# Two-layer network block: windowed attention, delta-rule recurrence, gated convolution and MLPs

A Trainium2 kernel in raw Bass, and a series of changes to it. Each change is traced through the code, then its result is given.

The kernel streams 143 weight blocks in order through two `raw` buffers: SP loads block `n + 2` into `raw[n % 2]` once `mod_used` or `split_ready` says that block `n` has been consumed. For projection blocks the ScalarE writes a rounded copy, the Pool writes the remainder, and the PE multiplies both parts. The modulation blocks 19 to 58 are consumed by the Pool inside the `Fori` over `PAIRS`, where five turns of two blocks are multiplied by `cs`, summed into `msum`, and reduced by the PE with a column of ones. The same loop runs the chunked recurrence for one pair of heads on PE, ScalarE, VectorE and, for some products and sums, the Pool. Explicit semaphores order the engines, and the semaphores of a phase are cleared by `clear_then_block`, while `raw_loaded` and `mod_used` count over the whole run.

## The inputs

The reference program's inputs, by name, type and shape:

~~~text
x: float32 [1, 512, 1024]
c: float32 [1, 1024]
ctx: float32 [1, 256, 1024]
c_ctx: float32 [1024]
mod_w: float32 [2, 1024, 6144]
mod_b: float32 [2, 6144]
norm_g: float32 [2, 4, 1024]
mlp_w1: float32 [2, 1024, 4096]
mlp_w2: float32 [2, 4096, 1024]
ab_w_in: float32 [1, 1024, 2688]
ab_w_out: float32 [1, 1024, 1024]
att_sink: float32 [1, 8]
rwkv_mu: float32 [1, 1920]
rwkv_w0: float32 [1, 2, 512]
rwkv_w2: float32 [1, 2, 64, 512]
rwkv_a0: float32 [1, 2, 512]
rwkv_a2: float32 [1, 2, 64, 512]
rwkv_g2: float32 [1, 128, 512]
rwkv_kk: float32 [1, 512]
rwkv_ka: float32 [1, 512]
rwkv_rk: float32 [1, 8, 64]
rwkv_ln_w: float32 [1, 512]
rwkv_ln_b: float32 [1, 512]
conv_w_in: float32 [1, 1024, 3072]
conv_w: float32 [1, 3, 1024]
conv_w_out: float32 [1, 1024, 1024]
~~~

## The kernel

This version passes the check below. Parts that the changes do not touch are left out, as marked.

~~~python
_PRM = [("modb0", 48), ("modb1", 48), ("g00", 8), ("g01", 8), ("g02", 8), ("g03", 8), ("g10", 8), ("g11", 8),
        ("g12", 8), ("g13", 8), ("mu", 15), ("w0", 8), ("a0", 8), ("kk", 4), ("ka", 4), ("rk", 4), ("lnw", 4),
        ("lnb", 4), ("cw", 24), ("sink", 8), ("c", 16)]
_CST = [("ident", 128), ("ones", 128), ("onesh", 128), ("scan", 768), ("upper", 64), ("upper_eq", 64), ("lower", 64),
        ("lvl1", 64), ("lvl1t", 64), ("eye64", 64), ("lvl", 5 * 64)]
_CSA = [("rot", 128), ("sel", 512), ("cos", 512), ("sin", 512), ("band_lo", 128), ("band_hi", 128)]
def _columns(table):
    at, out = 0, {}
    for name, n in table:
        out[name] = (at, n)
        at += n
    return out, at
def _constants(np, T, C, table):
    f = np.float32
    r, c = np.arange(128)[:, None], np.arange(128)[None, :]
    out = {"ident": r == c, "ones": np.ones((128, 128)), "onesh": r // 64 == c // 64}
    rot = np.where((c % 32 < 16) & (r == c + 16), -1.0, 0.0) + np.where((c % 32 >= 16) & (r == c - 16), 1.0, 0.0)
    out["rot"] = rot
    sel = []
    for kv in range(2):
        s = (r == kv * 64 + c % 64).astype(f)
        sel += [s, rot @ s]
# ... lines 23 to 39 left out
def build(nc, A):
# ... lines 41 to 44 left out
    ALU, ACT, AX = mybir.AluOpType, mybir.ActivationFunctionType, mybir.AxisListType
    MUL, ADD, SUB, MAX, MIN = ALU.mult, ALU.add, ALU.subtract, ALU.max, ALU.min
    P = 128
    T = A["x"].shape[2]
    C = A["ctx"].shape[2]
    KT = A["x"].shape[1]
    N = C + T
    D = KT * P
    EPS, GN_EPS = 1e-6, 64e-5
    DECAY = 0.6065306597126334
    HD = 64
    PAIRS = 4
    Q = 64
    G = 2 * N // P
    GD = N // P
    GC = C // P
    NBLK = A["w"].shape[0]
    S_MOD0A, S_IN, S_MOD, S_OUT, S_MLP0, S_CIN, S_COUT, S_MLP1 = 0, 8, 19, 59, 63, 95, 107, 111
    assert NBLK == S_MLP1 + 32
    prm_at, NPRM = _columns(_PRM)
# ... lines 65 to 71 left out
    def sb(stack, name, shape, dt=F32):
        return stack.enter_context(nc.sbuf_tensor(own(name), shape, dt))
    def sems(stack, *names):
        return [stack.enter_context(nc.semaphore(own(n))) for n in names]
    class Chain:
        def __init__(self, eng, sem):
            self.eng, self.sem, self.n = eng, sem, 0
        def __call__(self, ins):
            self.n += 1
            ins.then_inc(self.sem, 1)
            self.eng.wait_ge(self.sem, self.n)
    cst = sb(top, "cst", [P, NCST])
    prm = sb(top, "prm", [P, NPRM])
    x = sb(top, "xres", [P, KT, T])
    yb = sb(top, "yb", [P, KT, T])
    raw = [sb(top, f"raw{s}", [P, KT, 256]) for s in range(2)]
    mod0 = sb(top, "mod0", [P, 16, 2])
    mod = sb(top, "mod", [P, 96])
    cs = sb(top, "cs", [P, KT, 2])
    nsc = sb(top, "nsc", [P, 4, KT])
    small = sb(top, "small", [P, 64])
    psum = [top.enter_context(nc.psum_tensor(f"bank{i}", [P, 1024], F32)) for i in range(4)]
    def bank(i, lo=0, hi=512):
        return psum[i // 2][:, (i % 2) * 512 + lo:(i % 2) * 512 + hi]
    def K(name, lo=0, hi=None):
        a, n = cst_at[name]
        return cst[:, a + lo:a + (n if hi is None else hi)]
    def KA(name):
        a, n = csa_at[name]
        return csa[:, a:a + n]
    def R(name, lo=0, hi=None):
        a, n = prm_at[name]
        return prm[:, a + lo:a + (n if hi is None else hi)]
    raw_loaded = sems(top, "raw_loaded0", "raw_loaded1")
    hi_ready = sems(top, "hi_ready0", "hi_ready1")
    split_ready = sems(top, "split_ready0", "split_ready1")
    mod_used = sems(top, "mod_used0", "mod_used1")
    tile_done = [sems(top, f"tile_done{s}0", f"tile_done{s}1") for s in range(2)]
    tile_free = [sems(top, f"tile_free{s}0", f"tile_free{s}1") for s in range(2)]
    def is_mod(n):
        return n < S_IN or S_MOD <= n < S_OUT
    def nth(n):
        return sum(is_mod(m) == is_mod(n) for m in range(n % 2, n + 1, 2))
    def clear(stack_sems):
        with nc.Block() as block:
            @block.gpsimd
            def _(pool):
                for s in stack_sems:
                    pool.sem_clear(s)
    def sp_load(sp, n, up=0):
        sp.dma_start(raw[n % 2][:].rearrange("p k m -> p (k m)"), A["w"][n + up]).then_inc(raw_loaded[n % 2], 16)
    def sp_next(sp, n, up=0):
        if is_mod(n):
            sp.wait_ge(mod_used[n % 2], nth(n) + up // 2)
        else:
            sp.wait_ge(split_ready[n % 2], nth(n) + up // 2)
        sp_load(sp, n + 2, up)
    def act_hi(act, n, W, up=0):
        act.wait_ge(raw_loaded[n % 2], 16 * (n // 2 + 1) + 8 * up)
        if nth(n) > 1:
            act.wait_ge(tile_done[n % 2][1], nth(n) - 1 + up // 2)
        nc.scalar.activation(W[0][n % 2][:], raw[n % 2][:], ACT.Copy).then_inc(hi_ready[n % 2], 1)
    def pool_lo(pool, n, W, up=0):
        pool.wait_ge(hi_ready[n % 2], nth(n) + up // 2)
        nc.gpsimd.tensor_tensor(W[1][n % 2][:], raw[n % 2][:], W[0][n % 2][:].bitcast(F32), SUB)\
            .then_inc(split_ready[n % 2], 1)
    def pe_block(pe, n, W, H, up=0, tiles=2, parts=((0, None),), ready=None, start_k=0):
# ... lines 139 to 152 left out
    def clear_then_block(stack_sems):
        clear(stack_sems)
        return nc.Block()
# ... lines 156 to 168 left out
    W = [[sb(proj, f"w{i}{s}", [P, KT, 256], F32R) for s in range(2)] for i in range(2)]
    with ExitStack() as st:
# ... lines 171 to 173 left out
        S = sems(st, "const_in", "x_in", "csig", "cs_ready", "mod_done", "mod_ready", "sq_ready", "sq_used",
                 "ssum_done", "root_ready", "rst_ready", "hf_ready", "hs_ready", "hhi_ready", "hf_used", "dve_chain",
                 "csa_in")
        (const_in, x_in, csig, cs_ready, mod_done, mod_ready, sq_ready, sq_used, ssum_done, root_ready,
         rst_ready, hf_ready, hs_ready, hhi_ready, hf_used, dve_chain, csa_in) = S
        with nc.Block() as block:
            @block.sync
            def _(sp):
                sp.dma_start(prm[:], A["prm"]).then_inc(const_in, 16)
                sp_load(sp, 0)
                sp_load(sp, 1)
                with sp.Fori(0, S_IN // 2) as turn:
                    n = 2 * turn
                    for s in range(2):
                        sp_next(sp, s, n)
                sp.wait_ge(csa_in, 16)
            @block.scalar
            def _(act):
                act.dma_start(x[:], A["x"]).then_inc(x_in, 16)
                act.dma_start(ctxT, A["ctx"]).then_inc(x_in, 16)
                act.dma_start(cst[:], A["cst"]).then_inc(x_in, 16)
                act.dma_start(csa[:], A["csa"]).then_inc(csa_in, 16)
                act.wait_ge(const_in, 16)
                nc.scalar.activation(cs[:].rearrange("p k c -> p (k c)"), R("c"), ACT.Sigmoid).then_inc(csig, 1)
                act.wait_ge(x_in, 48)
                for k in range(KT):
# ... lines 200 to 219 left out
            def _(pe):
# ... lines 221 to 227 left out
                for n in range(S_IN):
                    pe.wait_ge(raw_loaded[n % 2], 16 * (n // 2 + 1))
                    for m in range(2):
                        for k in range(KT):
                            last = nc.tensor.matmul(bank(0, 4 * n + 2 * m, 4 * n + 2 * m + 2),
                                                    raw[n % 2][:, k, m * P:(m + 1) * P], cs[:, k, :],
                                                    start=k == 0, stop=k == KT - 1)
                    last.then_inc(mod_used[n % 2], 1)
            @block.vector
            def _(dve):
# ... lines 238 to 244 left out
                for s in range(2):
                    dve.wait_ge(mod_used[s], S_IN // 2)
                link(nc.vector.tensor_tensor(mod0[:], bank(0, 0, 32).rearrange("p (m c) -> p m c", c=2),
                                             R("modb0", 0, 16).unsqueeze(2).to_broadcast([P, 16, 2]), ADD))
# ... lines 249 to 259 left out
            def _(pool):
                for k in range(KT):
                    pool.wait_ge(hhi_ready, k + 1)
                    nc.gpsimd.tensor_tensor(hT[1][:, k], hf[k % 2], hT[0][:, k].bitcast(F32), SUB)\
                        .then_inc(hf_used, 1)
    with ExitStack() as st:
# ... lines 266 to 268 left out
        S = sems(st, "mus_ready", "pad_ready", "pad_used", "base_ready", "mixed", "dve_chain")
# ... lines 270 to 273 left out
        NB = S_MOD - S_IN
# ... lines 275 to 277 left out
        with clear_then_block(S) as block:
            @block.sync
            def _(sp):
                sp_next(sp, S_IN)
                with sp.Fori(0, (NB - 1) // 2) as turn:
                    up = 2 * turn
                    for j in range(2):
                        sp_next(sp, S_IN + 1 + j, up)
            @block.tensor
            def _(pe):
                b = lambda s, m: 2 * (2 * s + m)
                bc = lambda s, m: 2 * (2 * s + m) + 1
                both = ((b, (C, N)), (bc, (0, C)))
                for n in range(S_IN, S_IN + 2):
                    pe_block(pe, n, W, hT, parts=both[:1])
                with pe.Fori(0, (NB - 3) // 2) as turn:
                    up = 2 * turn
                    for j in range(2):
                        pe_block(pe, S_IN + 2 + j, W, hT, up=up, parts=both)
                pe_block(pe, S_MOD - 1, W, hT, tiles=1, parts=both[:1])
                pe.sem_inc(tile_done[(S_MOD - 1) % 2][1], 1)
            @block.gpsimd
            def _(pool):
                pool_lo(pool, S_IN, W)
                with pool.Fori(0, (NB - 1) // 2) as turn:
                    up = 2 * turn
                    for j in range(2):
                        pool_lo(pool, S_IN + 1 + j, W, up)
            @block.scalar
            def _(act):
                act_hi(act, S_IN, W)
                act_hi(act, S_IN + 1, W)
                for n in range(S_IN, S_MOD):
                    for m in range(2):
                        t = 2 * (n - S_IN) + m
                        if t > 20:
                            act.sem_inc(tile_free[n % 2][1], 1)
                            continue
                        act.wait_ge(tile_done[n % 2][m], nth(n))
# ... lines 317 to 334 left out
                        i.then_inc(tile_free[n % 2][m], 1)
                    if n + 2 < S_MOD:
                        act_hi(act, n + 2, W)
                act.wait_ge(mixed, 15)
# ... lines 339 to 341 left out
            def _(dve):
                link = Chain(dve, dve_chain)
                for i in range(2):
                    nc.vector.memset(pad[i][:], 0.0)
                nc.vector.tensor_scalar(mus[:, 1, :], R("mu"), 0.5, None, MUL)
                link(nc.vector.tensor_scalar(mus[:, 0, :], R("mu"), -1.0, 1.0, MUL, ADD))
                dve.sem_inc(mus_ready, 1)
                for j in range(15):
                    n, m = S_IN + (j + 6) // 2, j % 2
                    d, first = dest[j + 6]
                    segs = ((0, C), (C, N))[first > 0:]
                    dve.wait_ge(pad_ready, j + 1)
                    a = segs[0][0] + (2 if first else 0)
                    link(nc.vector.tensor_tensor(nb[j % 2][:, a:N + 2], pad[j % 2][:, a:N + 2],
                                                 pad[j % 2][:, a + 2:N + 4], ADD))
                    dve.sem_inc(pad_used, 1)
                    dve.wait_ge(tile_free[n % 2][m], nth(n))
                    for lo, hi in segs:
                        o = 2 * (lo > 0)
                        i = nc.vector.scalar_tensor_tensor(d[:, lo - first:hi - first], nb[j % 2][:, o + lo:o + hi],
                                                           mus[:, 1, j:j + 1], d[:, lo - first:hi - first], MUL, ADD)
                    i.then_inc(mixed, 1)
    proj.close()
    vtok = sb(att_in, "vtok", [P, GD, P])
    with ExitStack() as st:
        sq = [sb(st, f"ksq{i}", [P, N]) for i in range(2)]
        nrm = sb(st, "knorm", [P, PAIRS, N])
        S = sems(st, "ksq_ready", "knorm_sum", "knorm_used", "knorm_ready", "vt_done", "dve_chain")
        ksq_ready, knorm_sum, knorm_used, knorm_ready, vt_done, dve_chain = S
        with clear_then_block(S) as block:
            @block.tensor
            def _(pe):
                for g in range(GD):
                    last = nc.tensor.transpose(psum[3][:, g * P:(g + 1) * P], kvT[:, 1, g * P:(g + 1) * P], K("ident"))
                last.then_inc(vt_done, 1)
                for p in range(PAIRS):
                    pe.wait_ge(ksq_ready, p + 1)
                    if p >= 2:
                        pe.wait_ge(knorm_used, p - 1)
                    for lo, hi in ((0, 512), (512, N)):
                        last = nc.tensor.matmul(psum[1 + p % 2][:, lo:hi], K("onesh"), sq[p % 2][:, lo:hi],
                                                start=True, stop=True)
                    last.then_inc(knorm_sum, 1)
            @block.scalar
            def _(act):
                for p in range(PAIRS):
                    act.wait_ge(knorm_sum, p + 1)
                    nc.scalar.activation(nrm[:, p, :], psum[1 + p % 2][:, 0:N], ACT.Sqrt).then_inc(knorm_used, 1)
                act.wait_ge(vt_done, 1)
                nc.scalar.activation(vtok[:].rearrange("p g c -> p (g c)"), psum[3][:, 0:N], ACT.Copy)
            @block.vector
            def _(dve):
                link = Chain(dve, dve_chain)
                for p in range(PAIRS):
                    if p >= 2:
                        dve.wait_ge(knorm_sum, p - 1)
                    nc.vector.tensor_scalar(kkT[:, p, :], kT[:, p, :], R("kk", p, p + 1), None, MUL)
                    link(nc.vector.tensor_scalar(sq[p % 2][:], kT[:, p, :], R("kk", p, p + 1), None, MUL))
                    nc.vector.tensor_tensor(sq[p % 2][:], sq[p % 2][:], sq[p % 2][:], MUL).then_inc(ksq_ready, 1)
                for p in range(PAIRS):
                    dve.wait_ge(knorm_used, p + 1)
                    link(nc.vector.tensor_scalar(nrm[:, p, :], nrm[:, p, :], 1e-12, None, MAX))
                    link(nc.vector.reciprocal(nrm[:, p, :], nrm[:, p, :]))
                    link(nc.vector.tensor_tensor(kkT[:, p, :], kkT[:, p, :], nrm[:, p, :], MUL))
    NQ = T // P
    with ExitStack() as st:
# ... lines 408 to 415 left out
        S = sems(st, "sel_ready", "kd_done", "q_done", "rot_used", "kd_ready", "q_ready", "vs_ready", "s_done",
                 "max_ready", "exp_ready", "p_ready", "pt_done", "pt_ready", "o_done", "att_ready", "dve_chain",
                 "sink_ready")
        (sel_ready, kd_done, q_done, rot_used, kd_ready, q_ready, vs_ready, s_done, max_ready, exp_ready, p_ready,
         pt_done, pt_ready, o_done, att_ready, dve_chain, sink_ready) = S
        units = [(i, b, h) for i in range(2) for b in range(NQ) for h in range(2)]
        def keys(b):
            return [j for j in (b - 1, b, b + 1) if 0 <= j < NQ]
        with nc.Fori(0, 2) as kv:
            with clear_then_block(S) as block:
                @block.scalar
                def _(act):
                    nc.scalar.activation(selS[:].rearrange("p a c -> p (a c)"),
                                         csa[:, bass.ds(csa_at["sel"][0] + kv * 256, 256)], ACT.Copy)\
                        .then_inc(sel_ready, 1)
                    nc.scalar.activation(vS[:], vtok[:, :, bass.ds(kv * HD, HD)], ACT.Copy).then_inc(vs_ready, 1)
                    act.wait_ge(kd_done, 1)
                    nc.scalar.activation(kd[:, 0:C], psum[0][:, 0:C], ACT.Copy).then_inc(sel_ready, 1)
                    def transposed(u):
                        i, b, h = units[u]
                        w = (2 + len(keys(b))) * P
                        act.wait_ge(pt_done, u + 1)
                        if u >= 2:
                            act.wait_ge(o_done, u - 1)
                        nc.scalar.activation(pt[u % 2][:, 0:w], psum[2][:, 0:w], ACT.Copy).then_inc(pt_ready, 1)
                    for u, (i, b, h) in enumerate(units):
                        w = (2 + len(keys(b))) * P
                        act.wait_ge(max_ready, u + 1)
                        if u >= 2:
                            act.wait_ge(pt_done, u - 1)
                        nc.scalar.activation(pr[u % 2][:, 0:w], psum[u % 2][:, 0:w], ACT.Exp,
                                             bias=stat[u % 2][:, 1:2], scale=HD ** -0.5,
                                             accum_out=stat[u % 2][:, 2:3])
# ... lines 449 to 564 left out
    NCH = 2 * N // Q
    ND = N // Q
    TURNS = (S_OUT - S_MOD) // PAIRS // 2
    LVL = 5
# ... lines 569 to 571 left out
    AR = sb(drw, "AR", [P, G, 2, P])
    bt = sb(drw, "bt", [P, 2, N])
    kt = sb(drw, "kt", [P, 2, N])
    PC = sb(drw, "PC", [P, NCH])
    def chunked(ap):
        return ap.rearrange("p (n t) -> p n t", t=Q)
    def tiled(ap):
        return ap.rearrange("p (g t) -> p g t", t=P)
    with nc.Fori(0, PAIRS) as p:
        with ExitStack() as st:
# ... lines 582 to 585 left out
            S = sems(st, "lw_in", "lora_done", "sig_ready", "cum_ready", "exc_ready", "exp_ready", "kp_ready",
# ... lines 587 to 589 left out
            with clear_then_block(S) as block:
                @block.sync
                def _(sp):
                    sp.dma_start(lws[:], A["lw"][p]).then_inc(lw_in, 16)
                @block.tensor
                def _(pe):
                    pe.wait_ge(lw_in, 16)
                    for kind in range(2):
                        for d in range(2):
                            r = slice(d * HD, (d + 1) * HD)
                            for lo, hi in ((0, 512), (512, N)):
                                last = nc.tensor.matmul(psum[2 * kind + d][:, lo:hi], lws[r, kind, :],
                                                        lora[r, kind, lo:hi], start=True, stop=True)
                            last.then_inc(lora_done, 1)
                    pe.wait_ge(bsum_in, 1)
                    pe.wait_ge(sig_ready, 4)
                    nc.tensor.matmul(bank(0), K("onesh"), bb[:, 0, 0:T], start=True, stop=True).then_inc(bsum_done, 1)
# ... lines 607 to 626 left out
                def _(pool):
                    pool.wait_ge(sig_ready, 4)
                    for d in range(2):
                        i = nc.gpsimd.tensor_tensor(bb[:, d, :], kkT[:, p, :], al[:, d, :], MUL)
                    i.then_inc(bb_ready, 1)
                    pool.wait_ge(cum_ready, 1)
                    nc.gpsimd.tensor_tensor(sg[:], cum[:], sg[:], SUB).then_inc(exc_ready, 1)
                @block.vector
                def _(dve):
                    link = Chain(dve, dve_chain)
                    dve.wait_ge(sig_ready, 2)
                    nc.vector.tensor_tensor_scan(cum[:, 0, :], K("scan"), sg[:, 0, :], 0.0, MUL, ADD)
                    nc.vector.tensor_tensor_scan(cum[:, 1, :][:, ::-1], K("scan"), sg[:, 1, :][:, ::-1], 0.0, MUL,
                                                 ADD).then_inc(cum_ready, 1)
                    ka = prm[:, bass.ds(prm_at["ka"][0] + p, 1)]
                    link(nc.vector.tensor_scalar(oka[:], ka, -1.0, 1.0, MUL, ADD))
                    dve.wait_ge(sig_ready, 4)
# ... lines 644 to 664 left out
                    link(nc.vector.scalar_tensor_tensor(bb[:, 0, 0:T], bb[:, 1, 0:T],
                                                        prm[:, bass.ds(prm_at["rk"][0] + p, 1)], rT[:, p, :], MUL, MUL))
                    dve.sem_inc(bsum_in, 1)
                    dve.wait_ge(exp_ready, 3)
                    for d, n0, n1, rd in ((0, 0, GD, lambda ap: ap[:, 0:N]),
                                          (1, GD, GD + GC, lambda ap: ap[:, 0:C][:, ::-1]),
                                          (1, GD + GC, G, lambda ap: ap[:, C:N][:, ::-1])):
                        nc.vector.scalar_tensor_tensor(AR[:, n0:n1, 0, :], tiled(rd(kkS[:])), -1.0,
                                                       tiled(rd(Pv[:, d, :])), MUL, MUL)
                    dve.wait_ge(bsum_done, 1)
                    nc.vector.tensor_tensor(vT[:, p, C:N], bank(0), vT[:, p, C:N], MUL)
        with ExitStack() as st:
            att_, btt, ktt, vtt = (sb(st, n, [P, G, P]) for n in ("at_tok", "b_tok", "k_tok", "v_tok"))
            LT, X, XT, W1, MT = (sb(st, n, [P, 2 * G, Q]) for n in ("LT", "X", "XT", "W1", "MT"))
            RBT, RKT = (sb(st, n, [P, 4 * (GD - GC), Q]) for n in ("RBT", "RKT"))
            yS = sb(st, "yS", [P, T])
            Z = sb(st, "Z", [P, 2, ND + 1, Q])
            F, E, GP, U = LT, X, MT, W1
            S = sems(st, "t_done", "t_ready", "pb_done", "pk_done", "l_done", "pb_used", "pk_used", "l_used",
                     "xt0_ready", "x_ready", "w_done", "w_ready", "xx_done", "me_done", "me_ready", "fg_done", "fg_ready",
                     "u_done", "u_ready", "zp_done", "z_ready", "y_done", "dve_chain", "pool_chain", "mprod_ready",
                     "mod_done")
            (t_done, t_ready, pb_done, pk_done, l_done, pb_used, pk_used, l_used, xt0_ready, x_ready, w_done, w_ready,
             xx_done, me_done, me_ready, fg_done, fg_ready, u_done, u_ready, zp_done, z_ready, y_done, dve_chain,
             pool_chain, mprod_ready, mod_done) = S
            msum = [t[:].rearrange("p d n -> p (d n)") for t in (kt, vs)]
            NBT = 3
            def half(i):
                return slice(i * Q, (i + 1) * Q)
            def is_lat(g):
                return g % GD >= GC
            def lat(k):
                return k - 2 * GC * (1 + k // (2 * GD))
            def lat_blocks(b):
                ks = [2 * g + h for g in range(4 * b, 4 * b + 4) for h in range(2) if is_lat(g)]
                return ks[0], ks[-1] + 1
            def units(b):
                return [(g, h, c) for g in range(4 * b, 4 * b + 4) for h in range(2) for c in range(2)]
            def cols(i, b):
                return bank(i).rearrange("p (k j) -> p k j", j=Q)
# ... lines 705 to 710 left out
            with clear_then_block(S) as block:
                @block.sync
                def _(sp):
                    with sp.Fori(0, TURNS) as t:
                        for s in range(2):
                            n = S_MOD + s
                            sp.wait_ge(mod_used[n % 2], TURNS * p + t + nth(n))
                            sp_load(sp, n + 2, 2 * TURNS * p + 2 * t)
                @block.tensor
                def _(pe):
                    for b in range(NBT):
# ... lines 722 to 731 left out
                        for kk_, (src, tile, done, used) in enumerate(((bt, 2, pb_done, pb_used),
# ... lines 733 to 735 left out
                            for g, h, c in units(b):
                                at = 512 * h + (g - 4 * b) * P
                                w = 2 if is_lat(g) else 1
                                t0 = (g % GD) * P + c * Q
                                last = nc.tensor.matmul(psum[tile][half(c), at:at + w * Q],
                                                        src[half(h), g // GD, t0:t0 + Q], AR[half(h), g, 0:w, half(c)],
                                                        start=True, stop=True)
# ... lines 743 to 821 left out
                    for s in range(ND):
                        pe.wait_ge(z_ready, s + 1)
                        for d in range(2):
                            n = ND * d + s
                            for h in range(2):
                                at = (2 * (s % 2) + d) * Q
                                last = nc.tensor.matmul(bank(6 + h, at, at + Q)[half(n % 2)], E[half(h), n, :],
                                                        Z[half(h), d, s, :], start=True, stop=True)
                        last.then_inc(u_done, 1)
                        if s >= C // Q:
                            state_out(s)
                        pe.wait_ge(u_ready, s + 1)
                        for d in range(2):
                            n = ND * d + s
                            g, c = n // 2, n % 2
                            for h in range(2):
                                last = nc.tensor.matmul(bank(s % 2, d * Q, (d + 1) * Q)[half(h)],
                                                        btt[half(c), g, h * Q:(h + 1) * Q], U[half(c), 2 * g + h, :],
                                                        start=True, stop=True)
                        last.then_inc(zp_done, 1)
                        if s >= C // Q:
                            last = own_out(s)
                    last.then_inc(y_done, 1)
                    for s in range(2):
                        pe.wait_ge(mod_used[s], TURNS * p + (S_IN // 2 + TURNS))
                    pe.wait_ge(z_ready, ND + 1)
                    for t in range(TURNS):
                        for s in range(2):
                            for m in range(2):
                                at = 4 * t + 2 * s + m
                                last = nc.tensor.matmul(bank(0, at, at + 1),
                                                        msum[s][:, 256 * t + m * P:256 * t + (m + 1) * P],
                                                        K("ones", 0, 1), start=True, stop=True)
                    last.then_inc(mod_done, 1)
                @block.scalar
                def _(act):
                    for b in range(NBT):
                        act.wait_ge(t_done, b + 1)
                        for i, dst in enumerate((att_, btt, ktt, vtt)):
                            j = nc.scalar.activation(dst[:, 4 * b:4 * b + 4, :],
                                                     bank(i).rearrange("p (g c) -> p g c", c=P), ACT.Copy)
                        j.then_inc(t_ready, 1)
                    for b in range(NBT):
                        act.wait_ge(me_done, b + 1)
                        nc.scalar.activation(F[:, 8 * b:8 * b + 8, :], cols(2 * b, b), ACT.Copy)
                        for c in range(2):
                            i = nc.scalar.activation(of_chunks(E, b)[:, :, c, :],
                                                     chunk_bank(b, c).rearrange("p (g j) -> p g j", j=Q), ACT.Copy)
                        i.then_inc(me_ready, 1)
                @block.gpsimd
                def _(pool):
                    for b in range(NBT):
                        k = slice(8 * b, 8 * b + 8)
                        pool.wait_ge(pb_used, b + 1)
                        nc.gpsimd.tensor_tensor(XT[:, k, :], LT[:, k, :],
                                                K("lvl1t").unsqueeze(1).to_broadcast([P, 8, Q]), MUL)\
                            .then_inc(pool_chain, 1)
                        pool.wait_ge(pool_chain, b + 1)
                        nc.gpsimd.tensor_tensor(XT[:, k, :], XT[:, k, :],
                                                K("eye64").unsqueeze(1).to_broadcast([P, 8, Q]), ADD)\
                            .then_inc(xt0_ready, 1)
                    pool.wait_ge(pk_done, NBT)
                    with pool.Fori(0, TURNS) as t:
                        for s in range(2):
                            n = S_MOD + s
                            r = raw[n % 2]
                            pool.wait_ge(raw_loaded[n % 2], 16 * TURNS * p + 16 * t + 16 * (n // 2 + 1))
                            nc.gpsimd.tensor_tensor(r[:], r[:], cs[:, :, 0].unsqueeze(2).to_broadcast([P, KT, 256]),
                                                    MUL).then_inc(mprod_ready, 1)
                            for i, w in enumerate((4, 2)):
                                pool.wait_ge(mprod_ready, 6 * t + (3 * s + i + 1))
                                nc.gpsimd.tensor_tensor(r[:, 0:w, :], r[:, 0:w, :], r[:, w:2 * w, :], ADD)\
                                    .then_inc(mprod_ready, 1)
                            pool.wait_ge(mprod_ready, 6 * t + (3 * s + 3))
                            nc.gpsimd.tensor_tensor(msum[s][:, bass.ds(256 * t, 256)], r[:, 0, :], r[:, 1, :], ADD)\
                                .then_inc(mod_used[n % 2], 1)
                @block.vector
                def _(dve):
                    link = Chain(dve, dve_chain)
                    def wide(name, n, lo=0, hi=None):
                        return K(name, lo, hi).unsqueeze(1).to_broadcast([P, n, Q])
                    def wide2(name, n):
                        return K(name).unsqueeze(1).unsqueeze(1).to_broadcast([P, 2, n, Q])
                    nc.vector.memset(Z[:, :, 0, :], 0.0)
                    for b in range(NBT):
                        k0, k1 = lat_blocks(b)
                        for tile, done, used, lt, rt in ((2, pb_done, pb_used, LT, RBT), (3, pk_done, pk_used, MT, RKT)):
                            pp = psum[tile][:, :].rearrange("p (h g j) -> p h g j", h=2, j=P)
                            g0, g1 = k0 // 2 - 4 * b, k1 // 2 - 4 * b
                            dve.wait_ge(done, b + 1)
                            nc.vector.tensor_tensor(by_head(rt, lat(k0), lat(k1 - 1) + 1), pp[:, :, g0:g1, Q:P],
# ... lines 913 to 916 left out
                        link(nc.vector.tensor_tensor(by_head(X, 8 * b, 8 * b + 8),
                                                     psum[0][:, :].rearrange("p (h w) -> p h w", h=2)[:, :, 0:4 * Q]
                                                     .rearrange("p h (g j) -> p h g j", j=Q), wide2("lvl1", 4), MUL))
                        dve.sem_inc(l_used, 1)
                        dve.wait_ge(xt0_ready, b + 1)
                        nc.vector.tensor_tensor(X[:, 8 * b:8 * b + 8, :], X[:, 8 * b:8 * b + 8, :], wide("eye64", 8),
# ... lines 923 to 945 left out
                    dve.wait_ge(fg_ready, NBT)
                    dve.sem_inc(z_ready, 1)
                    for s in range(ND):
                        for d in range(2):
# ... lines 950 to 952 left out
                        link(i)
                        dve.wait_ge(u_done, s + 1)
                        c = s % 2
                        uf = [t[half(c), :, :].rearrange("p (d g h) v -> p d g h v", d=2, h=2)[:, :, s // 2, :, :]
                              for t in (U, F)]
                        up_ = psum[3][half(c), :].rearrange("p (h w) -> p h w", h=2)[:, :, 2 * Q * c:2 * Q * c + 2 * Q]
                        nc.vector.tensor_tensor(uf[0], up_.rearrange("p h (d v) -> p d h v", d=2), uf[1], ADD)\
                            .then_inc(u_ready, 1)
                        dve.wait_ge(zp_done, s + 1)
                        for d in range(2):
                            n = ND * d + s
                            i = nc.vector.scalar_tensor_tensor(Z[:, d, s + 1, :], bank(c, d * Q, (d + 1) * Q),
                                                               PC[:, n:n + 1], Z[:, d, s + 1, :], MUL, ADD)
                        i.then_inc(z_ready, 1)
                        dve.wait_ge(z_ready, s + 2)
                    dve.wait_ge(y_done, 1)
                    own_ = psum[2][:, :].rearrange("p (c d s j) -> p d s c j", c=2, d=2, j=Q)
                    for d in range(2):
# ... lines 971 to 977 left out
                    nc.vector.tensor_copy(rT[:, p, :], yS[:])
                    dve.wait_ge(mod_done, 1)
                    nc.vector.tensor_tensor(mod[:, bass.ds(4 * TURNS * p + 16, 4 * TURNS)], bank(0, 0, 4 * TURNS),
                                            prm[:, bass.ds(4 * TURNS * p + 16, 4 * TURNS)], ADD)
    drw.close()
    out_proj = ExitStack()
    W = [[sb(out_proj, f"wo{i}{s}", [P, KT, 256], F32R) for s in range(2)] for i in range(2)]
    h = [sb(out_proj, f"ho{i}", [P, KT, T], F32R) for i in range(2)]
    with ExitStack() as st:
# ... lines 987 to 989 left out
        S = sems(st, "g2_in", "mean_done", "yc_ready", "gsq_ready", "var_done", "root_ready", "yn_ready", "ys_ready",
# ... lines 991 to 995 left out
            def _(sp):
                sp.dma_start(g2[:], A["g2"]).then_inc(g2_in, 16)
            @block.tensor
            def _(pe):
                for i in range(PAIRS):
                    nc.tensor.matmul(bank(i), K("onesh"), rT[:, i, :], start=True, stop=True).then_inc(mean_done, 1)
                pe.wait_ge(g2_in, 16)
                for i in range(PAIRS):
                    nc.tensor.matmul(bank(4 + i), g2[:, i * P:(i + 1) * P], gT[:], start=True, stop=True)\
                        .then_inc(gate_done, 1)
                for i in range(PAIRS):
                    pe.wait_ge(gsq_ready, i + 1)
                    nc.tensor.matmul(bank(i), K("onesh"), sq[i % 2][:], start=True, stop=True).then_inc(var_done, 1)
# ... lines 1009 to 1046 left out
            def _(pool):
                pool.wait_ge(hi_made, 1)
                nc.gpsimd.tensor_tensor(h[1][:, 0:PAIRS, :], attT, h[0][:, 0:PAIRS, :].bitcast(F32), SUB)
                for i in range(PAIRS):
                    pool.wait_ge(hi_made, i + 2)
                    nc.gpsimd.tensor_tensor(h[1][:, PAIRS + i, :], rT[:, i, :], h[0][:, PAIRS + i, :].bitcast(F32),
                                            SUB).then_inc(lo_made, 1)
# ... lines 1054 to 1057 left out
            def _(sp):
                with sp.Fori(0, nb // 2) as turn:
                    up = 2 * turn
                    for j in range(2):
                        sp_next(sp, n0 + j, up)
            @block.gpsimd
            def _(pool):
                with pool.Fori(0, nb // 2) as turn:
                    up = 2 * turn
                    for j in range(2):
                        pool_lo(pool, n0 + j, W, up)
            @block.tensor
            def _(pe):
                with pe.Fori(0, nb // 2) as turn:
                    up = 2 * turn
                    for j in range(2):
                        pe_block(pe, n0 + j, W, h, up=up, parts=((one[0]),))
            @block.scalar
            def _(act):
                act_hi(act, n0, W)
                act_hi(act, n0 + 1, W)
                for j in range(nb):
                    n = n0 + j
                    for m in range(2):
                        act.wait_ge(tile_done[n % 2][m], nth(n))
                        nc.scalar.activation(evac(2 * j + m), bank(2 * (n % 2) + m), ACT.Copy)\
                            .then_inc(tile_free[n % 2][m], 1)
                    if j + 2 < nb:
                        act_hi(act, n + 2, W)
    def norms(layer, g_post, gate_tile, g_pre=None, pre_layer=None, pre_tile=None):
        with ExitStack() as st:
# ... lines 1089 to 1091 left out
            S = sems(st, "sq_ready", "sq_used", "root_ready", "x_ready", "hf_ready", "hs_ready", "hhi_ready", "hf_used",
# ... lines 1093 to 1124 left out
                def _(pe):
                    for i in range(rounds * KT):
                        pe.wait_ge(sq_ready, i + 1)
                        nc.tensor.matmul(bank(6 + i // KT), K("ones"), sq[i % 2][:], start=i % KT == 0,
                                         stop=i % KT == KT - 1).then_inc(sq_used, 1)
# ... lines 1130 to 1152 left out
                    def _(pool):
                        for k in range(KT):
                            pool.wait_ge(hhi_ready, k + 1)
                            nc.gpsimd.tensor_tensor(h[1][:, k], hf[k % 2][:], h[0][:, k].bitcast(F32), SUB)\
                                .then_inc(hf_used, 1)
    def mlp(n0, last_phase):
        with ExitStack() as st:
# ... lines 1160 to 1162 left out
            S = sems(st, "sq_ready", "hid_hi", "hid_ready", "dve_chain")
            sq_ready, hid_hi, hid_ready, dve_chain = S
            NB = 32
            with clear_then_block(S) as block:
                @block.sync
                def _(sp):
                    with sp.Fori(0, (NB - 2 * last_phase) // 2) as turn:
                        up = 2 * turn
                        for j in range(2):
                            sp_next(sp, n0 + j, up)
                @block.gpsimd
                def _(pool):
                    with pool.Fori(0, NB // 2) as turn:
                        up = 2 * turn
                        for j in range(2):
                            pool_lo(pool, n0 + j, W, up)
                @block.tensor
                def _(pe):
                    with pe.Fori(0, NB // 8) as turn:
                        up = 8 * turn
                        for j in range(8):
                            pe_block(pe, n0 + j, W, h if j < 4 else hid, up=up, parts=one,
                                     ready=(hid_ready, lambda k: up + k + 1) if j == 4 else None)
# ... lines 1186 to 1232 left out
    W = [[sb(tail, f"v{i}{s}", [P, KT, 256], F32R) for s in range(2)] for i in range(2)]
# ... lines 1234 to 1237 left out
    with ExitStack() as st:
# ... lines 1239 to 1241 left out
        S = sems(st, "u_ready", "c1_ready", "cv_ready", "chi_ready", "cv_used", "dve_chain")
        u_ready, c1_ready, cv_ready, chi_ready, cv_used, dve_chain = S
        dense(S_CIN, 12, lambda t: gates[:, t, :] if t < 2 * KT else u[:, t - 2 * KT, 1:T + 1], W, h)
        with clear_then_block(S) as block:
            @block.vector
            def _(dve):
                link = Chain(dve, dve_chain)
                nc.vector.memset(u[:, :, 0], 0.0)
                link(nc.vector.memset(u[:, :, T + 1], 0.0))
                for k in range(KT):
                    link(nc.vector.tensor_tensor(u[:, k, 1:T + 1], u[:, k, 1:T + 1], gates[:, KT + k, :], MUL))
                    dve.sem_inc(u_ready, 1)
                    dve.wait_ge(c1_ready, k + 1)
                    c = cv[k % 2]
                    for tap, o in ((0, 0), (2, 2)):
                        link(nc.vector.scalar_tensor_tensor(c[:], u[:, k, o:o + T],
                                                            R("cw", tap * KT + k, tap * KT + k + 1), c[:], MUL, ADD))
                    nc.vector.tensor_tensor(c[:], c[:], gates[:, k, :], MUL).then_inc(cv_ready, 1)
            @block.scalar
            def _(act):
                for k in range(KT):
                    act.wait_ge(u_ready, k + 1)
                    if k >= 2:
                        act.wait_ge(cv_used, k - 1)
                    nc.scalar.activation(cv[k % 2][:], u[:, k, 1:T + 1], ACT.Copy,
                                         scale=R("cw", KT + k, KT + k + 1)).then_inc(c1_ready, 1)
                    act.wait_ge(cv_ready, k + 1)
                    nc.scalar.activation(h[0][:, k], cv[k % 2][:], ACT.Copy).then_inc(chi_ready, 1)
            @block.gpsimd
            def _(pool):
                for k in range(KT):
                    pool.wait_ge(chi_ready, k + 1)
                    nc.gpsimd.tensor_tensor(h[1][:, k], cv[k % 2][:], h[0][:, k].bitcast(F32), SUB)\
                        .then_inc(cv_used, 1)
# ... lines 1276 to 1281 left out
def kernel(**inputs):
# ... lines 1283 to 1287 left out
    T, C, D = v["x"].shape[1], v["ctx"].shape[1], v["x"].shape[2]
    KT = D // 128
    def columns(a):
        return np.ascontiguousarray(a.reshape(-1, 128).T)
# ... lines 1292 to 1328 left out
    A = {k: nc.dram_tensor(k + "_in", a.shape, mybir.dt.from_np(a.dtype), kind="ExternalInput").ap()
         for k, a in arrays.items()}
    A["out"] = nc.dram_tensor("out_T", (128, KT, T), mybir.dt.float32, kind="ExternalOutput").ap()
# ... lines 1332 to 1336 left out
~~~

## The check

Each version is built for the chip and then run in the instruction-level simulator with its race detector on. The run must end, and the outputs must be finite and agree with the reference within bounds. A version can fail by a data race (a PSUM bank conflict among them), a semaphore race, a deadlock, NaN or inf, wrong values, a read of memory that it has not written, or a refusal by the build. The simulator fills memory that was never written with NaN and refuses most reads of bytes that still belong to an earlier tile.

## Change 1, to the kernel above

~~~diff
--- before.py
+++ after.py
@@ -682,11 +682,11 @@
             F, E, GP, U = LT, X, MT, W1
             S = sems(st, "t_done", "t_ready", "pb_done", "pk_done", "l_done", "pb_used", "pk_used", "l_used",
                      "xt0_ready", "x_ready", "w_done", "w_ready", "xx_done", "me_done", "me_ready", "fg_done", "fg_ready",
-                     "u_done", "u_ready", "zp_done", "z_ready", "y_done", "dve_chain", "pool_chain", "mprod_ready",
+                     "u_done", "u_ready", "zp_done", "z_ready", "y_done", "dve_chain", "pool_chain", "msum_ready",
                      "mod_done")
             (t_done, t_ready, pb_done, pk_done, l_done, pb_used, pk_used, l_used, xt0_ready, x_ready, w_done, w_ready,
              xx_done, me_done, me_ready, fg_done, fg_ready, u_done, u_ready, zp_done, z_ready, y_done, dve_chain,
-             pool_chain, mprod_ready, mod_done) = S
+             pool_chain, msum_ready, mod_done) = S
             msum = [t[:].rearrange("p d n -> p (d n)") for t in (kt, vs)]
             NBT = 3
             def half(i):
@@ -842,8 +842,7 @@
                         if s >= C // Q:
                             last = own_out(s)
                     last.then_inc(y_done, 1)
-                    for s in range(2):
-                        pe.wait_ge(mod_used[s], TURNS * p + (S_IN // 2 + TURNS))
+                    pe.wait_ge(msum_ready, 8 * TURNS)
                     pe.wait_ge(z_ready, ND + 1)
                     for t in range(TURNS):
                         for s in range(2):
@@ -887,14 +886,15 @@
                             r = raw[n % 2]
                             pool.wait_ge(raw_loaded[n % 2], 16 * TURNS * p + 16 * t + 16 * (n // 2 + 1))
                             nc.gpsimd.tensor_tensor(r[:], r[:], cs[:, :, 0].unsqueeze(2).to_broadcast([P, KT, 256]),
-                                                    MUL).then_inc(mprod_ready, 1)
+                                                    MUL).then_inc(msum_ready, 1)
                             for i, w in enumerate((4, 2)):
-                                pool.wait_ge(mprod_ready, 6 * t + (3 * s + i + 1))
+                                pool.wait_ge(msum_ready, 8 * t + (4 * s + i + 1))
                                 nc.gpsimd.tensor_tensor(r[:, 0:w, :], r[:, 0:w, :], r[:, w:2 * w, :], ADD)\
-                                    .then_inc(mprod_ready, 1)
-                            pool.wait_ge(mprod_ready, 6 * t + (3 * s + 3))
+                                    .then_inc(msum_ready, 1)
+                            pool.wait_ge(msum_ready, 8 * t + (4 * s + 3))
                             nc.gpsimd.tensor_tensor(msum[s][:, bass.ds(256 * t, 256)], r[:, 0, :], r[:, 1, :], ADD)\
-                                .then_inc(mod_used[n % 2], 1)
+                                .then_inc(msum_ready, 1)
+                            pool.sem_inc(mod_used[n % 2], 1)
                 @block.vector
                 def _(dve):
                     link = Chain(dve, dve_chain)
~~~

The Pool's partial sums all count on `msum_ready`, `mod_used` is raised by a separate `pool.sem_inc`, and the PE waits for `msum_ready` at `8 * TURNS` instead of for `mod_used`. Two things are to be checked: whether `msum_ready` at `8 * TURNS` means both `msum` buffers are fully written, and whether the last add has finished reading `raw` when `mod_used` lets `sp_load` refill it.

`clear_then_block(S)` clears `msum_ready` on every trip over `PAIRS`. Each pass of `for s in range(2)` issues four Pool instructions that carry `.then_inc(msum_ready, 1)`: one MUL, two ADDs from `enumerate((4, 2))`, and the ADD into `msum[s]`. That is 8 per turn, and `TURNS` is (59 - 19) // 4 // 2 = 5. The value 40 at `pe.wait_ge(msum_ready, 8 * TURNS)` needs all forty completions, so both `msum` buffers are written.

The last ADD reads `r[:, 0, :]` and `r[:, 1, :]`; the next line is `pool.sem_inc(mod_used[n % 2], 1)`. The wait before that ADD, at `8 * t + (4 * s + 3)`, covers the block's first three instructions and not that ADD. The Trainium skill (PSUM — Partial Sum Buffer) says that sequencer instructions such as semaphore operations wait for earlier work to be dispatched, not completed.

On the first turn n is 19. `mod_used[1]` goes from 4 to 5, which is `nth(19)`, so SP issues the load of block 21 into `raw[1]`. Nothing orders that write after the ADD's read.

Verdict: it fails with a data race.

Result: the version failed with a data race.

~~~text
RaceCondition: Single-core race (core 0)
WRITE(raw1) without proper synchronization with prior op READ(raw1) which is Pool instruction #37, but this WRITE is only synchronized with Pool instructions through #36. The current op is SDMA packets on HWDGE queue of SP (qSPDynamicHW) engines 0,1,2,3,4,5,6,7,8,9,10,11,12,13,14,15 (#23 on engine 0).
Prior Instruction I-3726 :  PL TensorTensor out=[dt.float32@kt_set:R[Pool_tmp_3731][[1536, 128], [1, 256]]] in=[dt.float32@raw1_set:[[2048, 128], [1, 256]], dt.float32@raw1_set+256:[[2048, 128], [1, 256]]] op=AluOpType.add  update:S[msum_ready]++1
[cut]
~~~

## Change 2, to the kernel above

~~~diff
--- before.py
+++ after.py
@@ -363,12 +363,19 @@
                     i.then_inc(mixed, 1)
     proj.close()
     vtok = sb(att_in, "vtok", [P, GD, P])
+    NM = S_OUT - S_MOD
     with ExitStack() as st:
         sq = [sb(st, f"ksq{i}", [P, N]) for i in range(2)]
         nrm = sb(st, "knorm", [P, PAIRS, N])
-        S = sems(st, "ksq_ready", "knorm_sum", "knorm_used", "knorm_ready", "vt_done", "dve_chain")
-        ksq_ready, knorm_sum, knorm_used, knorm_ready, vt_done, dve_chain = S
+        S = sems(st, "mod_done", "ksq_ready", "knorm_sum", "knorm_used", "knorm_ready", "vt_done", "dve_chain")
+        mod_done, ksq_ready, knorm_sum, knorm_used, knorm_ready, vt_done, dve_chain = S
         with clear_then_block(S) as block:
+            @block.sync
+            def _(sp):
+                with sp.Fori(0, NM // 2) as turn:
+                    up = 2 * turn
+                    for s in range(2):
+                        sp_next(sp, S_MOD + s, up)
             @block.tensor
             def _(pe):
                 for g in range(GD):
@@ -382,6 +389,17 @@
                         last = nc.tensor.matmul(psum[1 + p % 2][:, lo:hi], K("onesh"), sq[p % 2][:, lo:hi],
                                                 start=True, stop=True)
                     last.then_inc(knorm_sum, 1)
+                with pe.Fori(0, NM // 2) as turn:
+                    up = 2 * turn
+                    for s in range(2):
+                        n = S_MOD + s
+                        pe.wait_ge(raw_loaded[n % 2], 16 * (n // 2 + 1) + 8 * up)
+                        for m in range(2):
+                            for k in range(KT):
+                                last = nc.tensor.matmul(psum[0][:, bass.ds(4 * up + 4 * s + 2 * m, 2)],
+                                                        raw[n % 2][:, k, m * P:(m + 1) * P], cs[:, k, :],
+                                                        start=k == 0, stop=k == KT - 1)
+                        last.then_inc(mod_used[n % 2], 1)
             @block.scalar
             def _(act):
                 for p in range(PAIRS):
~~~

The key-norm block gains a loop that streams the blocks from `S_MOD` to `S_OUT` through `raw` and multiplies them by `cs` into `psum[0]`. Two things are to be checked: whether `sp_next` refills a `raw` buffer only after the new matmuls have read it, and whether the later `Fori` over `PAIRS` finds `raw`, `raw_loaded` and `mod_used` in the state its waits assume.

The earlier phases leave blocks 19 and 20 in `raw`, `raw_loaded` at 160 for buffer 1 and 176 for buffer 0, and `mod_used` at 4 each. The new PE loop waits for 160 and 176, rising by 16 per turn, and its last matmul on each block carries `.then_inc(mod_used[n % 2], 1)`. `sp_next` waits for 5 plus the turn, so within this loop each refill follows the read.

`NM // 2` is 20 turns, so the loop leaves `mod_used` at 24 in both slots and `raw_loaded[1]` at 480. The later SP loop still waits for `TURNS * p + t + nth(n)`, which runs from 5 to 24. Every such wait is already satisfied. At p = 0, turns 0 and 1 both load `raw[1]` with no completion between them. The Trainium skill (DMA: Bandwidth & Descriptors) says that one queue does not order two DMAs' writes.

The Pool's wait for 160 is stale too, but it stands behind `pool.wait_ge(pk_done, NBT)`, whereas SP needs nothing from that block. The two loads of `raw[1]` therefore race first.

Verdict: it fails with a data race.

Result: the version failed with a data race.

~~~text
RaceCondition: Single-core race (core 0)
WRITE(raw1) without proper synchronization with prior op WRITE(raw1) that updates raw_loaded1 to 496, but this WRITE only waited on raw_loaded1 >= 480. Both are SDMA packets (numbered per (queue, engine) ring, over the whole run, in the order their producers registered them): prior is packets on HWDGE queue of SP (qSPDynamicHW) engines 0,1,2,3,4,5,6,7,8,9,10,11,12,13,14,15 (#63 on engine 0); current is packets on HWDGE queue of SP (qSPDynamicHW) engines 0,1,2,3,4,5,6,7,8,9,10,11,12,13,14,15 (#65 on engine 0): same ring (engine 0), but no packet from #63 up to (not including) #65 carries DMB or [cut]
[cut]
~~~

## Change 3, to the kernel above

~~~diff
--- before.py
+++ after.py
@@ -682,11 +682,11 @@
             F, E, GP, U = LT, X, MT, W1
             S = sems(st, "t_done", "t_ready", "pb_done", "pk_done", "l_done", "pb_used", "pk_used", "l_used",
                      "xt0_ready", "x_ready", "w_done", "w_ready", "xx_done", "me_done", "me_ready", "fg_done", "fg_ready",
-                     "u_done", "u_ready", "zp_done", "z_ready", "y_done", "dve_chain", "pool_chain", "mprod_ready",
+                     "u_done", "u_ready", "zp_done", "z_ready", "y_done", "dve_chain", "pool_chain", "msum_ready",
                      "mod_done")
             (t_done, t_ready, pb_done, pk_done, l_done, pb_used, pk_used, l_used, xt0_ready, x_ready, w_done, w_ready,
              xx_done, me_done, me_ready, fg_done, fg_ready, u_done, u_ready, zp_done, z_ready, y_done, dve_chain,
-             pool_chain, mprod_ready, mod_done) = S
+             pool_chain, msum_ready, mod_done) = S
             msum = [t[:].rearrange("p d n -> p (d n)") for t in (kt, vs)]
             NBT = 3
             def half(i):
@@ -887,14 +887,15 @@
                             r = raw[n % 2]
                             pool.wait_ge(raw_loaded[n % 2], 16 * TURNS * p + 16 * t + 16 * (n // 2 + 1))
                             nc.gpsimd.tensor_tensor(r[:], r[:], cs[:, :, 0].unsqueeze(2).to_broadcast([P, KT, 256]),
-                                                    MUL).then_inc(mprod_ready, 1)
+                                                    MUL).then_inc(msum_ready, 1)
                             for i, w in enumerate((4, 2)):
-                                pool.wait_ge(mprod_ready, 6 * t + (3 * s + i + 1))
+                                pool.wait_ge(msum_ready, 8 * t + (4 * s + i + 1))
                                 nc.gpsimd.tensor_tensor(r[:, 0:w, :], r[:, 0:w, :], r[:, w:2 * w, :], ADD)\
-                                    .then_inc(mprod_ready, 1)
-                            pool.wait_ge(mprod_ready, 6 * t + (3 * s + 3))
+                                    .then_inc(msum_ready, 1)
+                            pool.wait_ge(msum_ready, 8 * t + (4 * s + 3))
                             nc.gpsimd.tensor_tensor(msum[s][:, bass.ds(256 * t, 256)], r[:, 0, :], r[:, 1, :], ADD)\
-                                .then_inc(mod_used[n % 2], 1)
+                                .then_inc(msum_ready, 1)
+                            pool.sem_inc(mod_used[n % 2], 1)
                 @block.vector
                 def _(dve):
                     link = Chain(dve, dve_chain)
~~~

The Pool's partial sums all count on `msum_ready`, the last add included, and `mod_used` is raised by a separate `pool.sem_inc`, while the PE still waits for `mod_used`. Two things are to be checked: whether the last add has finished reading `raw` when `mod_used` lets `sp_load` refill it, and whether `msum` is fully written when the PE's waits on `mod_used` pass.

For each block the Pool issues one MUL, two halving ADDs and the ADD into `msum[s]`, all counted on `msum_ready`. That last ADD reads `r[:, 0, :]` and `r[:, 1, :]`, and `pool.sem_inc(mod_used[n % 2], 1)` follows with no wait between; the preceding wait, at `8 * t + (4 * s + 3)`, proves three completions out of four. The Trainium skill (PSUM — Partial Sum Buffer) makes an update attached to the engine instruction the completion signal, while a sequencer's semaphore operation follows dispatch only. With n = 19 on the first turn, `mod_used[1]` rises from 4 to 5, SP's wait for `nth(19)` = 5 passes, and block 21 is written into `raw[1]` unordered with the ADD's read.

The PE waits for `TURNS * p + (S_IN // 2 + TURNS)`, 9 at p = 0. The final raise comes after the wait for 39 on `msum_ready`, so 39 of the 40 instructions are complete. The fortieth, the last slice of `msum[1]`, is not covered, which is a second race. It needs the fifth turn, so the refill of `raw[1]` on the first turn is met before it.

Verdict: it fails with a data race.

Result: the version failed with a data race.

~~~text
RaceCondition: Single-core race (core 0)
WRITE(raw1) without proper synchronization with prior op READ(raw1) which is Pool instruction #37, but this WRITE is only synchronized with Pool instructions through #36. The current op is SDMA packets on HWDGE queue of SP (qSPDynamicHW) engines 0,1,2,3,4,5,6,7,8,9,10,11,12,13,14,15 (#23 on engine 0).
Prior Instruction I-3731 :  PL TensorTensor out=[dt.float32@kt_set:R[Pool_tmp_3736][[1536, 128], [1, 256]]] in=[dt.float32@raw1_set:[[2048, 128], [1, 256]], dt.float32@raw1_set+256:[[2048, 128], [1, 256]]] op=AluOpType.add  update:S[msum_ready]++1
[cut]
~~~
